# A change to a kernel

A Trainium2 kernel in raw Bass. Each change is traced through the code before it is run; then its result is given, and at the end why.

## The inputs

From the reference program:

~~~python
D_MODEL = 1024
BATCH = 1
SEQ = 256
DEPTH = 2
DEC_BATCH = 1
DEC_SEQ = 512
PAST_LEN = 128
GRID_W = 64
N_MEM = 256
BLOCK = 128
EPS = 1e-6
ROPE_THETA = 10000.0
NEG_INF = -1e30
A_HEADS = 8
A_KV_HEADS = 2
A_HEAD_DIM = 64
A_GROUP = A_HEADS // A_KV_HEADS
A_Q = A_HEADS * A_HEAD_DIM
A_KV = A_KV_HEADS * A_HEAD_DIM
B_HEADS = 8
B_Q_RANK = 384
B_KV_RANK = 256
B_NOPE = 64
B_ROPE = 32
B_V = 64
B_QK = B_NOPE + B_ROPE
C_HEADS = 8
C_KV_HEADS = 2
C_HEAD_DIM = 64
C_GROUP = C_HEADS // C_KV_HEADS
C_WINDOW = 128
C_Q = C_HEADS * C_HEAD_DIM
C_KV = C_KV_HEADS * C_HEAD_DIM
X_HEADS = 4
X_HEAD_DIM = 64
X_Q = X_HEADS * X_HEAD_DIM
N_BRANCH = 4
N_EXPERTS = 16
EC_FACTOR = 2
D_EXPERT = 1024
A_WIDTH = A_Q + 2 * A_KV
B_WIDTH = B_Q_RANK + B_KV_RANK + B_ROPE
C_WIDTH = C_Q + 2 * C_KV
X_WIDTH = X_Q
IN_A = 0
IN_B = IN_A + A_WIDTH
IN_C = IN_B + B_WIDTH
IN_X = IN_C + C_WIDTH
IN_G = IN_X + X_WIDTH
IN_WIDTH = IN_G + N_BRANCH * D_MODEL
BR_A = 0
BR_B = BR_A + A_Q
BR_X = BR_C + C_Q
~~~

The reference program's inputs, by name, type and shape:

~~~text
x_prompt: float32 [1, 256, 1024]
x_sample: float32 [1, 512, 1024]
mem_prompt: float32 [1, 256, 1024]
mem_sample: float32 [1, 256, 1024]
norm1_g: float32 [2, 1024]
w_in: float32 [2, 1024, 6560]
a_q_norm: float32 [2, 64]
a_k_norm: float32 [2, 64]
b_q_a_norm: float32 [2, 384]
b_w_q_b: float32 [2, 384, 768]
b_kv_a_norm: float32 [2, 256]
b_w_kv_b: float32 [2, 256, 1024]
b_q_norm: float32 [2, 96]
b_k_norm: float32 [2, 96]
c_q_norm: float32 [2, 64]
c_k_norm: float32 [2, 64]
c_sink: float32 [2, 8]
x_q_norm: float32 [2, 64]
x_k_norm: float32 [2, 64]
mem_norm_g: float32 [2, 1024]
w_mem_kv: float32 [2, 1024, 512]
w_branch: float32 [2, 1792, 1024]
w_out: float32 [2, 1024, 1024]
norm2_g: float32 [2, 1024]
w_router: float32 [2, 1024, 16]
w_gate_up: float32 [2, 16, 1024, 2048]
w_down: float32 [2, 16, 1024, 1024]
~~~

## The kernel

This version passes the check below. Parts that the changes do not touch are left out, as marked.

~~~python
from contextlib import ExitStack
import concourse.bass as bass
from concourse import mybir
F32 = mybir.dt.float32
F32R = mybir.dt.float32r
U32 = mybir.dt.uint32
ALU = mybir.AluOpType
ACT = mybir.ActivationFunctionType
AX = mybir.AxisListType
P = 128
DEPTH = 2
D = 1024
KD = D // P
SEQS = [(0, 2), (2, 4)]
# ... lines 15 to 23 left out
CAP = sum(CAPS)
# ... lines 25 to 30 left out
NGATE = 16
# ... lines 32 to 40 left out
MWEIGHTS = 7
# ... lines 42 to 46 left out
class Signal:
    def __init__(self, sem, n, unit=1, lead=LEAD):
        self.sem, self.n, self.unit, self.lead = sem, n, unit, lead
    def start(self, eng):
        if self.lead:
            eng.sem_inc(self.sem, self.lead * self.unit)
    def at(self, layer, k):
        return (layer * self.n + k + 1 + self.lead) * self.unit
class Branch:
# ... lines 56 to 64 left out
    def hs(self, u):
        return sum(last for *_, last in self.units[:u])
    def last_prep(self, it):
        return self.prep0 + (it + 1) * self.nprep - 1
    def nkt(self, s):
        return 2 if self.name == "X" else SEQS[s][1]
# ... lines 71 to 77 left out
    def key_tile(self, s):
        return 2 * s if self.name == "X" else SEQS[s][0]
# ... lines 80 to 93 left out
BR = {
# ... lines 95 to 97 left out
    "X": Branch("X", 1, 4, HD, 144, 48, 12, 66, 8),
# ... lines 99 to 102 left out
def gate_plan(slots):
    cost = [n + 32 for _, _, n in GPARTS for _ in range(3 * KD)]
    steps = [(i, m) for i in range(4) for m in range(3 * KD)]
    plan, done, spent = [[] for _ in range(slots)], {}, 0
# ... lines 107 to 125 left out
PER = {"A": 12, "B": 12, "C": 8, "X": 12}
FRONT = {"A": 5, "B": 0, "C": 5, "X": 7}
FIRST = {"A": 1, "B": 1, "C": 2, "X": 1}
HI_AT = {12: (1, 3, 5, 7), 8: (0, 2, 3, 5)}
LO_AT = {12: (2, 4, 6, 8), 8: (1, 3, 4, 6)}
def gate_of(name, it):
    return {"A": 2 * it, "B": 4 + it, "C": 8 + 3 * it, "X": 14}[name]
# ... lines 133 to 137 left out
def build(nc, x_in, mem_in, w, gains, tables, y_prompt, y_sample):
    ctx = ExitStack()
    with ctx:
        def sb(name, shape, dt=F32):
            return ctx.enter_context(nc.sbuf_tensor(name, shape, dt))
        signals = []
        def sig(name, n, unit=1, lead=LEAD):
            s = Signal(ctx.enter_context(nc.semaphore(name)), n, unit, lead)
            signals.append(s)
            return s
# ... lines 148 to 339 left out
        def m_weight(w):
            raw, hi = w % 2, 2 + w % 2
            k = 2 if w == MWEIGHTS - 1 else 4
            return tuple(t.rearrange("p (k n) -> p k n", k=k) for t in (mw_raw[:, raw, :], mw_r[:, hi, :], mw_r[:, raw, :]))
        def o_parts(b):
            return ((o_raw0, o_hi0, o_lo0), (o_raw1, o_hi1, o_lo1), (o_raw0, o_hi0, o_lo0), (oX, oX_hi, oX_lo))[b]
        O_PART0 = (0, 4, 10, 8)
# ... lines 347 to 373 left out
        bank = [ctx.enter_context(nc.psum_tensor(f"bank{i}", [P, 512], F32)) for i in range(8)]
        def row_bank(i, h):
            return bank[(0 if i < MT + 2 else 4) + 2 * (i % 2) + h]
        def row_turned_to(i, hi):
            if i < MT:
                return (memT_hi if hi else memT_lo), slice(i * P, (i + 1) * P)
            return (hT_hi if hi else hT_lo), slice((i - MT) * P, (i - MT + 1) * P)
# ... lines 381 to 390 left out
        passed = {e: ctx.enter_context(nc.semaphore(f"passed_{e}")) for e in ("act", "pool", "pe", "dve", "sp")}
# ... lines 392 to 420 left out
        bc_root = sig("bc_root", 1)
        bc_done = sig("bc_done", 1)
        pq_done = sig("pq_done", NPREP)
        prep_t = sig("prep_t", 74)
        prep_ev = sig("prep_ev", 74)
        prep_lo = sig("prep_lo", 32)
        x_twice = sig("x_twice", 1)
        bw_in = [dma_sig(f"bw_in{i}", 4) for i in range(2)]
        bp_mm = sig("bp_mm", 24)
        bp_ev = sig("bp_ev", 24)
        sc_mm = sig("sc_mm", 168)
        sc_max = sig("sc_max", 168)
        c_bias = sig("c_bias", 48)
        p_exp = sig("p_exp", 168)
        p_rec = sig("p_rec", 168)
        p_norm = sig("p_norm", 168)
        p_turn = sig("p_turn", 168)
        p_ev = sig("p_ev", 168)
        p_lo = sig("p_lo", 168)
        v_hi = sig("v_hi", 9)
        v_lo = sig("v_lo", 9)
        pv_mm = sig("pv_mm", 56)
        o_half = sig("o_half", 56)
        o_ev = sig("o_ev", 56)
        o_out = dma_sig("o_out", 12)
        o_in = [dma_sig(f"o_in{i}", 1) for i in range(3)]
        fg_mm = sig("fg_mm", 4 * NGATE)
        fg_ev = sig("fg_ev", 4 * NGATE)
        fg_out = [dma_sig(f"fg_out{i}", 2 * NGATE) for i in range(2)]
        mw_in = [dma_sig(f"mw_in{i}", 4 - i) for i in range(2)]
        mw_hi = sig("mw_hi", 3 + MWEIGHTS)
        mw_lo = sig("mw_lo", 3 + MWEIGHTS)
        oc_hi = sig("oc_hi", 14)
        oc_lo = sig("oc_lo", 14)
        g_in = [dma_sig(f"g_in{i}", 4) for i in range(2)]
        g_sig = sig("g_sig", 32)
        br_mm = sig("br_mm", 64)
        br_ev = sig("br_ev", 64)
        acc_made = sig("acc_made", 20)
        acc_own = sig("acc_own", 4)
        mt_hi = sig("mt_hi", KD)
        mt_lo = sig("mt_lo", KD)
        wo_in = [dma_sig(f"wo_in{i}", 1) for i in range(4)]
        wo_hi_made = sig("wo_hi_made", 4)
        wo_lo_made = sig("wo_lo_made", 4)
        x_in2 = dma_sig("x_in2", 1)
        out_mm = sig("out_mm", 12)
        out_ev = sig("out_ev", 12)
        r2_root = sig("r2_root", 6)
        xg_made = sig("xg_made", 12)
        r2_inv = sig("r2_inv", 6)
        r2_normed = sig("r2_normed", 5)
        h_last = sig("h_last", 1)
        x_out = dma_sig("x_out", 5)
        x_last = sig("x_last", 1, 16, 0)
        h_out = [dma_sig(f"h_out{i}", 3) for i in range(2)]
        r2_turn = sig("r2_turn", 12)
        r2_ev = sig("r2_ev", 12)
        rl_mm = sig("rl_mm", 6)
        rl_max = sig("rl_max", 6)
        rl_exp = sig("rl_exp", 6)
        rl_aff = sig("rl_aff", 6)
        aff_t = sig("aff_t", 2)
# ... lines 484 to 507 left out
        def z_part(j, hi):
            if j in (3, 4):
                return (z_hi if hi else z_lo)[:, j - 3, :]
            if j == 7:
                return z_hi[:, 0 if hi else 1, :]
            return (whi if hi else wlo)[:, j % 2, :]
        def z_columns(g, k, hi):
            j = next(j for j, (n, k0, k1) in Z_PIECES.items() if n == g and k0 <= k < k1)
            i, width = k - Z_PIECES[j][1], Z_COLS[g][1]
            return z_part(j, hi)[:, i * width:(i + 1) * width]
# ... lines 518 to 538 left out
        def v_raw(br, it):
            if br.name == "B":
                return VS[:].rearrange("p t (h c) -> p t h c", h=2)
            if br.name == "X":
                return mkv[:, :, 4 * HD:8 * HD].rearrange("p t (h c) -> p t h c", h=4)
            return Z[:, 2, :, (2 + it) * HD:(3 + it) * HD]
        def o_of(br, h, s):
            t0, nt = SEQS[s]
            r, c = slice(h % 2 * HD, (h % 2 + 1) * HD), slice(t0 * P, (t0 + nt) * P)
            if br.name == "X":
# ... lines 549 to 552 left out
        def v_parts(br):
            return {"B": VLB, "X": VLX}[br.name] if br.name in "BX" else VL2
        def v_index(br, it):
            return {"A": 0, "B": 2, "C": 6, "X": 8}[br.name] + it
# ... lines 557 to 575 left out
        def _(sp):
# ... lines 577 to 607 left out
            for l in range(DEPTH):
# ... lines 609 to 690 left out
                sp.sem_inc(passed["sp"], 1)
                sp.wait_ge(prep_t.sem, prep_t.at(l, BR["X"].last_prep(0)))
                def load_o(b):
                    sp.dma_start(o_parts(b)[0][:], o_rows[4 * b * P:4 * (b + 1) * P, :].rearrange("(k p) n -> p k n", p=P))\
                      .then_inc(o_in[b].sem, 16)
                def load_branch(w):
                    src = kpn(lay(w_branch, l))
                    src = src[:, 4 * (w // 2):4 * (w // 2) + 4, w % 2 * 512:(w % 2 + 1) * 512] if w < 6 else src[:, 12:14, :]
                    sp.dma_start(m_weight(w)[0], src).then_inc(mw_in[w % 2].sem, 16)
# ... lines 700 to 716 left out
                for i in range(2):
                    sp.wait_ge(fg_out[i].sem, fg_out[i].at(l, 2 * NGATE - 1))
                    sp.sem_inc(passed["sp"], 1)
# ... lines 720 to 724 left out
                for p in range(6):
                    sp.wait_ge(br_mm.sem, br_mm.at(l, 8 * p + 7))
                    if p + 2 < MWEIGHTS:
# ... lines 728 to 757 left out
                for i, t in enumerate(TILES):
                    if i == NT - 1:
                        sp.wait_ge(out_mm.sem, out_mm.at(l, 11))
                        for n in range(3):
                            load_half_m(n, 0, m_in_half[n])
                        load_pair_m(l * NE, 3)
                        continue
                    sp.wait_ge(r2_normed.sem, r2_normed.at(l, i))
                    sp.dma_start(x_rows(l, t), X2[:, t, :]).then_inc(x_out.sem, 16)
                    sp.dma_start(h_rows[t * P:(t + 1) * P, :], H2[:, i % 2, :]).then_inc(h_out[i % 2].sem, 16)
                sp.wait_ge(xs_in.sem, xs_in.at(l, 0))
                for n in range(3):
                    load_half_m(n, 1, m_in_pair[n])
                for i in range(4):
                    load_down(l * NE, i)
                with sp.Fori(0, NE - 1) as e:
                    m_loads(e)
            sp.wait_ge(x_out.sem, x_out.at(DEPTH - 1, 4))
            sp.wait_ge(x_last.sem, x_last.at(DEPTH - 1, 0))
            sp.wait_ge(y_done.sem, y_done.at(DEPTH - 1, NE - 1))
        @block.gpsimd
        def _(pool):
            start_signals(pool, 0)
            pool.memset(ones[:], 1.0)
            pool.memset(eps_t[:], EPS)
            pool.drain()
            pool.affine_select(out=ident[:], in_=ones[:], compare_op=ALU.is_equal, fill=0.0, base=0,
                               pattern=[[-1, P]], channel_multiplier=1).then_inc(s_cst, 1)
# ... lines 786 to 791 stand in the diff
                    pool.wait_ge(p_rec.sem, p_rec.at(l, br.unit0 + it * nu + u))
                    pool.sem_inc(passed["pool"], 1)
# ... lines 794 to 799 stand in the diff
                        norm_p(l, BR[name], it)
                        if name == "C" and it == 0:
                            for t in range(MT):
                                ins = pool.tensor_copy(KX[:, t, :, :].rearrange("p h (c d) -> p h c d", c=2),
                                                       mkv[:, t, 0:4 * HD].rearrange("p (h d) -> p h d", h=4)
                                                       .unsqueeze(2).to_broadcast([P, 4, 2, HD]))
                            ins.then_inc(x_twice.sem, 1)
                norm_p(l, BR["X"], 0)
                for i in [*range(16), 16, 18, 20, 22]:
                    c = i % 8
                    pool.wait_ge(br_ev.sem, br_ev.at(l, 17 + 2 * i))
                    pool.tensor_tensor(mT[:, c, :], mT[:, c, :], gp[:, i % 2, :], ALU.add).then_inc(acc_made.sem, 1)
                def gather(e, col):
                    pool.tensor_copy(ig[:], idxT[:, bass.ds(col, 1)]).then_inc(ig_ok.sem, 1)
                    pool.wait_ge(ig_ok.sem, ig_ok.at(l, e - 1))
                    pool.sem_inc(passed["pool"], 1)
                    pool.indirect_dma_start(XS[:], None, h_rows[:, :], bass.IndirectOffsetOnAxis(ap=ig[:], axis=0))\
                        .then_inc(xs_in.sem, 16)
                pool.wait_ge(gn2_in.sem, gn2_in.at(l, 0))
                pool.sem_inc(passed["pool"], 1)
                for g in POOL_ROWS:
                    i, cols = g // 2, slice(g % 2 * 512, g % 2 * 512 + 512)
                    pool.wait_ge(h_out[i % 2].sem, h_out[i % 2].at(l, i // 2 - 1))
                    pool.sem_inc(passed["pool"], 1)
                    pool.wait_ge(out_ev.sem, out_ev.at(l, g))
                    pool.tensor_tensor(H2[:, i % 2, cols], X2[:, TILES[i], cols], g_n2[:, cols], ALU.mult).then_inc(xg_made.sem, 1)
                pool.wait_ge(out_ev.sem, out_ev.at(l, 2 * NT - 1))
                pool.dma_start(x_rows(l, TILES[NT - 1]), X2[:, TILES[NT - 1], :]).then_inc(x_last.sem, 16)
                pool.wait_ge(r2_turn.sem, r2_turn.at(l, 2 * NT - 1))
                pool.sem_inc(passed["pool"], 1)
                pool.wait_ge(r2_inv.sem, r2_inv.at(l, NT - 1))
                pool.sem_inc(passed["pool"], 1)
                i = (NT - 1) % 2
                pool.tensor_scalar(H2[:, i, :], H2[:, i, :], row_rt[:, i:i + 1], 1.0, ALU.mult, ALU.mult).then_inc(h_last.sem, 1)
                for i in range(2):
                    pool.wait_ge(h_out[i].sem, h_out[i].at(l, 2))
                    pool.sem_inc(passed["pool"], 1)
                pool.wait_ge(top_ev.sem, top_ev.at(l, 0))
                pool.sem_inc(passed["pool"], 1)
# ... lines 839 to 841 left out
                def expert(e, first, last):
                    if not last:
                        col = 1 if first else pool.snap(e + 1)
                        pool.wait_ge(xs_t.sem, xs_t.at(l, 2 * e + 1))
                        pool.sem_inc(passed["pool"], 1)
                        gather(e + 1, col)
                    if not first:
# ... lines 849 to 851 left out
                        pool.sem_inc(y_done.sem, 1)
# ... lines 853 to 855 left out
                    pool.sem_inc(passed["pool"], 1)
                    if l + 1 == DEPTH:
# ... lines 858 to 861 left out
                        pool.sem_inc(passed["pool"], 1)
                    if first:
                        pool.wait_ge(x_out.sem, x_out.at(l, 4))
                        pool.sem_inc(passed["pool"], 1)
                        pool.wait_ge(x_last.sem, x_last.at(l, 0))
                        pool.sem_inc(passed["pool"], 1)
                    pool.wait_ge(y_ev.sem, y_ev.at(l, 2 * e + 1))
                    pool.sem_inc(passed["pool"], 1)
# ... lines 870 to 878 left out
                    if last:
# ... lines 880 to 882 left out
                        pool.sem_inc(y_done.sem, 1)
# ... lines 884 to 888 left out
        def _(act):
            def hi_gemm(l, slot, k, used, last_use):
                act.wait_ge(w_in_slot[slot].sem, w_in_slot[slot].at(l, k))
                act.wait_ge(used.sem, used.at(l, last_use))
                act.activation(whi[:, slot, :], wraw[:, slot, :], ACT.Copy).then_inc(hi_made.sem, 1)
            def hi_quarter(l, i, slot, k, used, last_use, part):
                if i == 0:
                    act.wait_ge(w_in_slot[slot].sem, w_in_slot[slot].at(l, k))
                    act.sem_inc(passed["act"], 1)
                    act.wait_ge(used.sem, used.at(l, last_use))
                c = slice(i * 512, (i + 1) * 512)
                act.activation(whi[:, slot, c], wraw[:, slot, c], ACT.Copy).then_inc(hi_part.sem, 1)
            def gate_copy(l, g, i):
                n = GPARTS[i][2]
                act.wait_ge(fg_mm.sem, fg_mm.at(l, 4 * g + i))
                act.wait_ge(fg_out[i % 2].sem, fg_out[i % 2].at(l, 2 * g + i // 2 - 1))
                act.activation(fgs[:, i % 2, 0:n], gate_banks[i % 2][:, 0:n], ACT.Copy).then_inc(fg_ev.sem, 1)
            def hi_moe(l, e, pos):
# ... lines 907 to 909 left out
                act.activation(m_hi(pos), m_raw(pos), ACT.Copy).then_inc(hi_made.sem, 1)
            def row_squares(l, n):
                act.wait_ge(xin_in[n].sem, xin_in[n].at(l, 0))
                act.sem_inc(passed["act"], 1)
# ... lines 914 to 920 left out
            def mem_copy(l, g):
                c = g // MT
                act.wait_ge(mem_mm.sem, mem_mm.at(l, g))
                act.activation(mkv[:, g % MT, c * CW:(c + 1) * CW], bank[4 + (g + 2) % 4][:, 0:CW], ACT.Copy)\
                   .then_inc(mem_ev.sem, 1)
            def row_high(l, i):
                act.wait_ge(row_turned.sem, row_turned.at(l, i))
                to, c = row_turned_to(i, True)
                for h in range(2):
                    ins = act.activation(to[:, 4 * h:4 * h + 4, c],
                                         row_bank(i, h)[:].rearrange("p (k n) -> p k n", k=4), ACT.Copy)
                ins.then_inc(row_hi.sem, 1)
            def z_copy(l, g, t):
# ... lines 934 to 936 left out
                if g == 0:
                    ins = act.activation(Z[:, 0, t, :], b[:, 0:256], ACT.Copy)
                elif g == 1:
                    ins = act.activation(Z[:, 1:3, t, :], b[:].rearrange("p (c n) -> p c n", c=2), ACT.Copy)
                elif g == 2:
                    ins = act.activation(ZB[:, t, 0:416], b[:, 0:416], ACT.Copy)
                else:
                    act.activation(ZB[:, t, 416:640], b[:, 0:224], ACT.Copy)
                    ins = act.activation(krope[:, t, :], b[:, 224:256], ACT.Copy)
                ins.then_inc(z_ev.sem, 1)
            def z_high(l, j):
# ... lines 948 to 952 left out
                act.activation(z_part(j, True)[:, 0:n], wraw[:, j % 2, 0:n], ACT.Copy).then_inc(hi_made.sem, 1)
# ... lines 954 to 962 left out
            def prep_copies(l, k0, parts):
                for i, (dst, rows, cols) in enumerate(parts):
                    act.wait_ge(prep_t.sem, prep_t.at(l, k0 + i))
                    act.activation(dst, prep_banks[i % 3][0:rows, 0:cols], ACT.Copy)\
# ... lines 967 to 974 left out
                act.activation(stat[:, 0:NT], stat[:, 0:NT], ACT.Sqrt, bias=eps_t[:, 0:1], scale=1.0 / QR)
                act.activation(stat[:, NT:2 * NT], stat[:, NT:2 * NT], ACT.Sqrt, bias=eps_t[:, 0:1], scale=1.0 / KVR)\
                   .then_inc(bc_root.sem, 1)
            def cx_square(l, it, u):
                if u not in CX_AT or (it, CX_AT[u]) not in CX_PIECES:
                    return
                h = CX_AT[u]
                n = CX_PIECES.index((it, h))
                act.drain()
                act.wait_ge(cx_sum.sem, cx_sum.at(l, n - 1))
                src = cx_piece(it, h)
                act.activation(sq_c[:].rearrange("p (t n) -> p t n", t=src.shape[1]), src, ACT.Square).then_inc(cx_sq.sem, 1)
            def cx_roots(l, c):
                act.wait_ge(cx_sum.sem, cx_sum.at(l, max(n for n, (p, h) in enumerate(CX_PIECES) if p == c)))
                return act.activation(cx_stat(c), cx_stat(c), ACT.Sqrt, bias=eps_t[:, 0:1], scale=1.0 / HD)
            def out_half(l, br, it, u):
                h, s, t, last = br.units[u]
                act.wait_ge(pv_mm.sem, pv_mm.at(l, br.hs0 + it * (2 * br.heads) + br.hs(u)))
                if br.name != "X":
                    n = it * (br.heads // 2) + br.pair0 + h // 2
                    act.wait_ge(o_out.sem, o_out.at(l, n - (1 if br.name == "B" else 2)))
                act.activation(o_of(br, h, s), o_bank(h, s, slice(HD, P)), ACT.Copy).then_inc(o_half.sem, 1)
            def v_high(l, br, it):
                act.activation(v_parts(br)[:][..., 0:HD], v_raw(br, it), ACT.Copy).then_inc(v_hi.sem, 1)
            def o_high(l, b, k):
                if b < 3:
                    act.wait_ge(o_in[b].sem, o_in[b].at(l, 0))
# ... lines 1002 to 1018 stand in the diff
                per, g0 = PER[br.name], gate_of(br.name, it)
                copies = {}
                for c in range(nu // per):
                    _, done = gate_slots(br.name, c, nu // per)
                    for i in range(4):
                        copies.setdefault(c * per + done[i] + (done[i] >= 0), []).append((g0 + c, i))
                def exps(u):
                    h, s, t, last = br.units[u]
                    n = br.window(u)[1] * P
                    act.wait_ge(sc_max.sem, sc_max.at(l, u0 + u))
                    if br.name == "C":
                        n += 1
                        src = PR[:, u % 3, 0:n]
                    else:
                        act.wait_ge(p_turn.sem, p_turn.at(l, u0 + u - 3))
                        src = score_banks[u % 3][:, 0:n]
                    act.activation(PR[:, u % 3, 0:n], src, ACT.Exp, bias=nmax[:, u % 4:u % 4 + 1],
                                   accum_out=psums[:, u % 4:u % 4 + 1]).then_inc(p_exp.sem, 1)
                exps(0)
                exps(1)
                v_high(l, br, it)
                for g, i in copies.get(-1, []):
                    gate_copy(l, g, i)
                for u, (h, s, t, last) in enumerate(br.units):
                    if u >= 2 and br.units[u - 2][3]:
                        out_half(l, br, it, u - 2)
                    if u + 2 < nu:
                        exps(u + 2)
                    act.wait_ge(p_turn.sem, p_turn.at(l, u0 + u))
                    t0, _ = SEQS[s]
                    if t == t0:
                        act.wait_ge(pv_mm.sem, pv_mm.at(l, br.hs0 + it * (2 * br.heads) + br.hs(u) - 1))
                    k0, n = br.window(u)
                    act.activation(PH[:, k0:k0 + n, (t - t0) * P:(t - t0 + 1) * P],
                                   bank[3 + u % 2][:, 0:n * P].rearrange("p (k n) -> p k n", k=n), ACT.Copy)\
# ... lines 1054 to 1061 stand in the diff
                        hi_quarter(l, HI_AT[per].index(u % per), *halves[u // per])
                for u in (nu, nu + 1):
                    for g, i in copies.get(u, []):
                        gate_copy(l, g, i)
                if br.name == "B" and it == br.its - 1:
                    cx_roots(l, 3).then_inc(x_root.sem, 1)
                    act.preload_act_table(ACT.Exp)
                for u in (nu - 2, nu - 1):
                    if br.units[u][3]:
                        out_half(l, br, it, u)
            def squares_a(l):
                act.activation(sq_q, zq, ACT.Square)
                act.activation(sq_m, mkv[:, :, 0:256], ACT.Square)
                act.activation(sq_k, zk, ACT.Square).then_inc(pq_sq.sem, 1)
            def turned_ac(l, br, it):
                k0 = it * br.nprep + br.prep0
                prep_copies(l, k0, [(K2[:, 0, c:c + n], P, n) for c, n in ((0, 512), (512, 256))])
                for i in range(2, 6):
                    j, (c, n) = i // 2 - 1, ((0, 512), (512, 256))[i % 2]
                    b = prep_banks[i % 3]
                    act.wait_ge(prep_t.sem, prep_t.at(l, k0 + i))
                    act.activation(Q4[0:HD, 2 * j, c:c + n], b[0:HD, 0:n], ACT.Copy)
                    act.activation(Q4[HD:P, 2 * j + 1, c:c + n], b[HD:P, 0:n], ACT.Copy).then_inc(prep_ev.sem, 1)
            for t, name, done in ((g_mem, "mem_norm_g", row_gain_in[0]), (g_n1, "norm1_g", row_gain_in[1])):
                act.dma_start(t[:], gains[name][0:1, :].to_broadcast([P, D])).then_inc(done.sem, 16)
            start_signals(act, 2)
            act.preload_act_table(ACT.Sqrt)
            act.wait_ge(s_cst, 1)
            for l in range(DEPTH):
                if l == 0:
# ... lines 1092 to 1097 left out
                    def first_high(h, loaded, value, done):
                        act.wait_ge(loaded, value)
                        c = slice(h * SLOT // 2, (h + 1) * SLOT // 2)
                        act.activation(whi[:, 0, c], wraw[:, 0, c], ACT.Copy).then_inc(done, 1)
# ... lines 1102 to 1148 left out
                for it in range(BR["A"].its):
# ... lines 1150 to 1152 left out
                    attend(l, BR["A"], it, [[(1, 4, z_mm, 3 * NT - 1, 0), (0, 5, fg_mm, 3, 1)],
                                            [(1, 5, fg_mm, 7, 2), (0, 6, fg_mm, 11, 3)]][it])
                prep_copies(l, B_CPREP0, [(cT[:, k, c:c + n], P, n) for k in range(5) for c, n in ((0, 512), (512, 256))])
                br = BR["B"]
                for i2 in range(br.its // 2):
                    for sub in range(2):
                        it = i2 * 2 + sub
                        hi_gemm(l, 1, it + 6, fg_mm, it * 4 + 15)
                        for t in range(NT):
# ... lines 1162 to 1164 left out
                            act.activation(QS[:, t * 2 * BQK:(t + 1) * 2 * BQK], b[:, 0:2 * BQK], ACT.Copy)
                            act.activation(KS[:, t * 2 * BQK:(t + 1) * 2 * BQK].rearrange("p (h c) -> p h c", h=2)[:, :, 0:HD],
                                           kv[:, :, 0:HD], ACT.Copy)
                            act.activation(VS[:, t, :].rearrange("p (h c) -> p h c", h=2), kv[:, :, HD:2 * HD], ACT.Copy)\
# ... lines 1169 to 1173 left out
                        for t in range(NT):
                            act.wait_ge(z_mm.sem, z_mm.at(l, it * NT + (ZX * NT + t)))
                            act.sem_inc(passed["act"], 1)
                            act.activation(Z[:, it, t, :], bank[3 + t % 3][:, 0:256], ACT.Copy)\
# ... lines 1178 to 1187 left out
                for it in range(BR["C"].its):
                    turned_ac(l, BR["C"], it)
                    attend(l, BR["C"], it, [((m + 20) % 2, (m + 20) // 2, fg_mm, 4 * (6 + m) + 3, 7 + m)
                                            for m in range(3 * it + 1, 3 * it + 4)])
                br = BR["X"]
                act.wait_ge(o_out.sem, o_out.at(l, 10))
                act.sem_inc(passed["act"], 1)
                for i, (kind, n, *half) in enumerate(X_PARTS):
                    b = prep_banks[i % 3]
                    act.wait_ge(prep_t.sem, prep_t.at(l, br.prep0 + i + int(X_PARTS[i] == ("Q", 1, 0))))
                    if kind == "K":
                        act.activation(xk(n, 0), b[:], ACT.Copy).then_inc(prep_ev.sem, 1)
                        continue
                    c, w = ((0, 512), (512, 256))[half[0]]
                    act.activation(xq[2 * n][0:HD, c:c + w], b[0:HD, 0:w], ACT.Copy)
                    act.activation(xq[2 * n + 1][HD:P, c:c + w], b[HD:P, 0:w], ACT.Copy).then_inc(prep_ev.sem, 1)
                attend(l, br, 0, [(1, 13, fg_mm, 4 * 13 + 3, 14)])
                def weight_high(w, used):
                    act.wait_ge(mw_in[w % 2].sem, mw_in[w % 2].at(l, w // 2))
                    act.sem_inc(passed["act"], 1)
                    act.wait_ge(used.sem, used.at(l, 4 * 15 + 3 if w == 1 else 8 * (w - 2) + 7))
                    raw, hi, _ = m_weight(w)
                    act.activation(hi, raw, ACT.Copy).then_inc(mw_hi.sem, 1)
                def out_high(q):
                    act.wait_ge(wo_in[q].sem, wo_in[q].at(l, 0))
                    act.sem_inc(passed["act"], 1)
                    act.wait_ge(br_mm.sem, br_mm.at(l, 31 if q < 2 else 47))
                    if q < 2:
                        ins = act.activation((wo_hi0, wo_hi1)[q][:], wo_raw(q), ACT.Copy)
                    else:
                        for h in range(2):
                            ins = act.activation(((wo_hi2a, wo_hi2b), (wo_hi3a, wo_hi3b))[q - 2][h][:],
                                                 wo_raw(q)[:, 2 * h:2 * h + 2, :], ACT.Copy)
                    ins.then_inc(wo_hi_made.sem, 1)
                def merged_high(c):
# ... lines 1223 to 1226 left out
                    act.sem_inc(passed["act"], 1)
                    act.activation(mT_hi[:, c, :], mT[:, c, :], ACT.Copy).then_inc(mt_hi.sem, 1)
                for p in range(MSTEPS):
# ... lines 1230 to 1232 left out
                    if p + 1 < MWEIGHTS:
                        weight_high(p + 1, br_mm if p else fg_mm)
                    if p in (0, 2):
                        for k in range(4):
                            o_high(l, (1, None, 2)[p], k)
                    if p == 1:
                        for k in range(2):
                            o_high(l, 3, k)
# ... lines 1241 to 1258 left out
                def turned_high(t, h):
                    act.wait_ge(rl_mm.sem, rl_mm.at(l, t - 1))
                    act.wait_ge(r2_turn.sem, r2_turn.at(l, 2 * t + h))
                    act.activation(H2T[:, 4 * h:4 * h + 4, :], bank[4 + h][:].rearrange("p (k n) -> p k n", k=4),
                                   ACT.Copy).then_inc(r2_ev.sem, 1)
                mean_square(0)
                for t in range(NT):
# ... lines 1266 to 1274 left out
                    if t < NT - 1:
                        act.wait_ge(r2_inv.sem, r2_inv.at(l, t))
                        act.activation(H2[:, t % 2, :], H2[:, t % 2, :], ACT.Copy, scale=row_rt[:, t % 2:t % 2 + 1])\
# ... lines 1278 to 1282 left out
                    if t == NSAMPLE - 1:
                        act.wait_ge(aff_t.sem, aff_t.at(l, 0))
                        act.activation(affT[:, SEQS[1][0] * P:NTOK], bank[7][0:NE, :], ACT.Copy).then_inc(aff_ev.sem, 1)
# ... lines 1286 to 1289 left out
                for pos in range(AHEAD):
                    act.wait_ge(m_in_half[pos].sem, m_in_half[pos].at(l, 0))
                    act.wait_ge(m_used.sem, m_used.at(l, pos - WSLOTS))
                    act.activation(m_hi(pos), m_raw(pos), ACT.Copy).then_inc(hi_made.sem, 1)
                def part_copies(l, turned, k, b, dst, done):
                    act.wait_ge(turned.sem, turned.at(l, k))
                    act.activation(dst, bank[b][:, 0:4 * CAP].rearrange("p (k n) -> p k n", k=4), ACT.Copy)\
                       .then_inc(done.sem, 1)
                act.wait_ge(x_out.sem, x_out.at(l, 4))
                act.sem_inc(passed["act"], 1)
                act.wait_ge(x_last.sem, x_last.at(l, 0))
                act.sem_inc(passed["act"], 1)
# ... lines 1302 to 1314 left out
                def expert(e, last):
                    for pos in range(MPOS):
# ... lines 1317 to 1331 left out
                        if pos in (10, 11):
# ... lines 1333 to 1335 left out
                            act.sem_inc(passed["act"], 1)
                            act.wait_ge(m_used.sem, m_used.at(l, MPOS * e + pos))
                            act.sem_inc(passed["act"], 1)
                            gate = valT[:, bass.ds(ex, 1)] if not last else valT[:, ex:ex + 1]
                            act.activation(YS[:, i * 512:(i + 1) * 512], bank[4 + i][0:CAP, :], ACT.Copy, scale=gate)\
# ... lines 1341 to 1348 left out
        def _(dve):
# ... lines 1350 to 1372 left out
            def row_low(l, i):
                dve.wait_ge(row_hi.sem, row_hi.at(l, i))
                (lo, c), (hi, _) = row_turned_to(i, False), row_turned_to(i, True)
                for h in range(2):
                    ins = dve.tensor_tensor(lo[:, 4 * h:4 * h + 4, c],
                                            row_bank(i, h)[:].rearrange("p (k n) -> p k n", k=4),
                                            hi[:, 4 * h:4 * h + 4, c], ALU.subtract)
# ... lines 1380 to 1392 left out
            def inv_roots(l, k, parts):
                dve.wait_ge(pq_sq.sem, pq_sq.at(l, k))
                for c, n, size, src in parts:
                    ins = dve.tensor_reduce(stat[:, c:c + n], src, AX.X, ALU.add)
# ... lines 1397 to 1432 left out
            def norms_a(l, between):
                dve.wait_ge(pq_sq.sem, pq_sq.at(l, PREP_A))
                dve.tensor_reduce(stat[:, 0:48], sq_q.rearrange("p r (g d) -> p (r g) d", d=HD), AX.X, ALU.add)
                dve.tensor_reduce(stat_m[:], sq_m.rearrange("p t (g d) -> p (t g) d", d=HD), AX.X, ALU.add)
                dve.tensor_reduce(stat[:, 48:60], sq_k.rearrange("p t (g d) -> p (t g) d", d=HD), AX.X, ALU.add)\
# ... lines 1438 to 1456 left out
            def cx_norm(l, it, u):
                if u - 1 in CX_AT and (it, CX_AT[u - 1]) in CX_PIECES:
# ... lines 1459 to 1462 left out
                    dve.tensor_reduce(stat_c[:, c:c + 12], sq_c[:].rearrange("p (g d) -> p g d", d=HD), AX.X, ALU.add)\
# ... lines 1464 to 1492 left out
            def double_keys(name):
                for h in range(2):
                    dve.tensor_copy(k_twice[name][h].rearrange("p t (c d) -> p t c d", c=2),
                                    Z[:, 2, :, h * HD:(h + 1) * HD].unsqueeze(2).to_broadcast([P, NT, 2, HD]))
            def bc_norm(l, t):
                if t == 0:
                    dve.wait_ge(bc_root.sem, bc_root.at(l, 0))
                    dve.reciprocal(stat[:, 0:2 * NT], stat[:, 0:2 * NT])
                    dve.drain()
                dve.scalar_tensor_tensor(out=ZB[:, t, 0:QR], in0=ZB[:, t, 0:QR], scalar=stat[:, t:t + 1],
                                         in1=g_bc[:, 0:QR], op0=ALU.mult, op1=ALU.mult)
                dve.scalar_tensor_tensor(out=ZB[:, t, QR:QR + KVR], in0=ZB[:, t, QR:QR + KVR],
                                         scalar=stat[:, NT + t:NT + t + 1], in1=g_bc[:, QR:QR + KVR],
                                         op0=ALU.mult, op1=ALU.mult)
                if t == NT - 1:
                    dve.drain().then_inc(bc_done.sem, 1)
            def low_ac(l, br, it, i):
                k0 = it * br.nprep + br.prep0
                c, n = ((0, 512), (512, 256))[i % 2]
                b = prep_banks[i % 3]
                dve.wait_ge(prep_ev.sem, prep_ev.at(l, k0 + i))
                if i < 2:
                    dve.tensor_tensor(K2[:, 1, c:c + n], b[:, 0:n], K2[:, 0, c:c + n], ALU.subtract)\
                       .then_inc(prep_lo.sem, 1)
                    return
                j = i // 2 - 1
                dve.tensor_tensor(Q4[HD:P, 2 * j, c:c + n], b[0:HD, 0:n], Q4[0:HD, 2 * j, c:c + n], ALU.subtract)
                dve.tensor_tensor(Q4[0:HD, 2 * j + 1, c:c + n], b[HD:P, 0:n], Q4[HD:P, 2 * j + 1, c:c + n], ALU.subtract)\
                   .then_inc(prep_lo.sem, 1)
            def o_low(l, b, k):
                dve.wait_ge(oc_hi.sem, oc_hi.at(l, O_PART0[b] + k))
                raw, hi, lo = o_parts(b)
                dve.tensor_tensor(lo[:, k, :], raw[:, k, :], hi[:, k, :], ALU.subtract).then_inc(oc_lo.sem, 1)
            def merge_low(l, u):
                if u in (14, 16, 18, 20):
                    i = (u - 14) // 2
# ... lines 1529 to 1535 stand in the diff
                u0 = br.unit0 + it * nu
                per = PER[br.name]
                if br.name == "C":
                    c = it * 4
                    dve.tensor_copy(it_slope[:], slopes[:, bass.ds(c, 4)])
                    dve.tensor_copy(it_sink[:], sinks[:, bass.ds(c, 4)])
                    dve.drain()
                def biased(u):
                    h, s, t, last = br.units[u]
                    k0, n = br.window(u)
                    n *= P
                    dve.wait_ge(sc_mm.sem, sc_mm.at(l, u0 + u))
                    dve.wait_ge(p_turn.sem, p_turn.at(l, u0 + u - 3))
                    o = (3 - (t - SEQS[s][0]) + k0) * P
                    dve.tensor_copy(PR[:, u % 3, n:n + 1], it_sink[:, h:h + 1])
                    dve.scalar_tensor_tensor(out=PR[:, u % 3, 0:n], in0=ndist[:, o:o + n], scalar=it_slope[:, h:h + 1],
                                             in1=score_banks[u % 3][:, 0:n], op0=ALU.mult, op1=ALU.add).then_inc(c_bias.sem, 1)
                def top(u):
                    n = br.window(u)[1] * P + 1
                    dve.wait_ge(c_bias.sem, c_bias.at(l, it * nu + u))
                    dve.tensor_reduce(nmax[:, u % 4:u % 4 + 1], PR[:, u % 3, 0:n], AX.X, ALU.max, negate=True)\
                       .then_inc(sc_max.sem, 1)
                def maxima(u):
                    n = br.window(u)[1] * P
                    dve.wait_ge(sc_mm.sem, sc_mm.at(l, u0 + u))
                    dve.tensor_reduce(nmax[:, u % 4:u % 4 + 1], score_banks[u % 3][:, 0:n], AX.X, ALU.max, negate=True)\
                       .then_inc(sc_max.sem, 1)
# ... lines 1563 to 1588 left out
                for u, (h, s, t, last) in enumerate(br.units):
# ... lines 1590 to 1612 left out
                    if br.name == "X":
# ... lines 1614 to 1625 left out
            for l in range(DEPTH):
# ... lines 1627 to 1689 left out
                        dve.drain().then_inc(krope_in.sem, 1)
                        n = 2 * NT * BQK
                        inv_roots(l, it + PREP_BP,
                                  [(0, 24, BQK, SQ[:, 0:2 * n].rearrange("p (g d) -> p g d", d=BQK))])
                        for i, T in enumerate((QS, KS)):
                            by_stat(T[:, 0:n].unsqueeze(1), 12 * i, 1, 12, BQK)
                        dve.drain()
                        for i, T in enumerate((QS, KS)):
                            by_gain(T[:, 0:n].unsqueeze(1), g_b[:, i, :], 1, 12, BQK)
                        dve.drain()
                        rope_b(QS, 0)
                        rope_b(KS, 768)
                        dve.drain().then_inc(pq_done.sem, 1)
                        attend(l, br, it, [(0, it + 4)])
                for it in range(BR["C"].its):
                    if it == 0:
                        dve.tensor_scalar(PH[:, 0, 256:512], ndist[:, 0:256], 0.0, None, ALU.mult)
                        dve.tensor_scalar(PL[:, 0, 256:512], ndist[:, 0:256], 0.0, None, ALU.mult)
                    attend(l, BR["C"], it, [((m + 20) % 2, 7 + m) for m in range(3 * it + 1, 3 * it + 4)])
                for i, (kind, n, *half) in enumerate(X_PARTS):
                    b = prep_banks[i % 3]
                    dve.wait_ge(prep_ev.sem, prep_ev.at(l, BR["X"].prep0 + i))
                    if kind == "K":
                        dve.tensor_tensor(xk(n, 1), b[:], xk(n, 0), ALU.subtract).then_inc(prep_lo.sem, 1)
                        continue
                    c, w = ((0, 512), (512, 256))[half[0]]
                    even, odd = xq[2 * n], xq[2 * n + 1]
# ... lines 1717 to 1722 stand in the diff
                    dve.tensor_tensor(lo, raw, hi, ALU.subtract).then_inc(mw_lo.sem, 1)
                def out_low(q):
                    dve.wait_ge(wo_hi_made.sem, wo_hi_made.at(l, q))
                    for h in range(2):
                        k = slice(2 * h, 2 * h + 2)
                        hi = ((wo_hi0[:, k], wo_hi1[:, k])[q] if q < 2 else
                              ((wo_hi2a, wo_hi2b), (wo_hi3a, wo_hi3b))[q - 2][h][:])
                        ins = dve.tensor_tensor(wo_lo(q)[:, k, :], wo_raw(q)[:, k, :], hi, ALU.subtract)
                    ins.then_inc(wo_lo_made.sem, 1)
                def merged_low(c):
                    dve.wait_ge(mt_hi.sem, mt_hi.at(l, c))
                    dve.tensor_tensor(mT_lo[:, c, :], mT[:, c, :], mT_hi[:, c, :], ALU.subtract).then_inc(mt_lo.sem, 1)
                for p in range(MSTEPS):
                    for i in range(4):
                        dve.wait_ge(g_sig.sem, g_sig.at(l, 4 * p + i))
                        n0, c = 4 * (p - 2) + i, 4 * (p % 2) + i
                        own = p >= 6 and c % 2 == 1
                        for h, (t0, n) in enumerate(((256, 512), (0, 256))):
                            q = 8 * p + 2 * i + h
                            dve.wait_ge(br_mm.sem, br_mm.at(l, q))
                            if own and c >= 3:
                                dve.wait_ge(acc_own.sem, acc_own.at(l, c // 2 - 1))
                            elif p >= 2:
                                dve.wait_ge(acc_made.sem, acc_made.at(l, 15 + c // 2 if p >= 6 and c >= 2 else n0 - 2))
                            out = mT[:, c, t0:t0 + n] if p < 2 else gp[:, n0 % 2, t0:t0 + n]
                            dve.tensor_tensor(out, G[:, p % 2, i, t0:t0 + n], bank[q % 8][:, 0:n], ALU.mult).then_inc(br_ev.sem, 1)
                        if own:
                            dve.wait_ge(br_ev.sem, br_ev.at(l, 8 * p + 2 * i + 1))
                            dve.tensor_tensor(mT[:, c, :], mT[:, c, :], gp[:, 1, :], ALU.add).then_inc(acc_own.sem, 1)
                        if i == 0 and p + 1 < MWEIGHTS:
                            weight_low(p + 1)
                        if p == 0:
                            o_low(l, 1, i)
                        if p == 1 and i >= 2:
                            o_low(l, 3, i - 2)
                        if p == 2 and i >= 2:
                            o_low(l, 2, 2 * i - 4)
                            o_low(l, 2, 2 * i - 3)
# ... lines 1761 to 1783 left out
                def affinity(i):
                    dve.wait_ge(rl_mm.sem, rl_mm.at(l, i))
                    dve.tensor_reduce(rst[:, i, 0:1], bank[6][:, 0:NE], AX.X, ALU.max, negate=True)
# ... lines 1787 to 1853 left out
                def low_parts(hi_done, k, b, dst, hi, done):
                    dve.wait_ge(hi_done.sem, hi_done.at(l, k))
                    dve.tensor_tensor(dst, bank[b][:, 0:4 * CAP].rearrange("p (k n) -> p k n", k=4), hi, ALU.subtract)\
# ... lines 1857 to 1891 left out
        def _(pe):
# ... lines 1893 to 1903 left out
            def group3(out, t, slot, width, hi=hT_hi, lo=hT_lo, ks=range(KD)):
# ... lines 1905 to 1907 left out
                for k in ks:
                    ins = product3(out, hi[:, k, c], lo[:, k, c], wh[:, k, :], wl[:, k, :], k == 0, k == KD - 1)
# ... lines 1910 to 1929 left out
            def gate_part(l, g, i, m, j):
# ... lines 1931 to 1940 left out
                if m == 3 * KD - 1:
                    ins.then_inc(fg_mm.sem, 1)
            def attend(l, br, it, j0):
# ... lines 1944 to 1949 left out
                def scores(u):
# ... lines 1951 to 1958 left out
                    if br.name == "X":
# ... lines 1960 to 2026 left out
            for l in range(DEPTH):
# ... lines 2028 to 2068 left out
                pe.sem_inc(passed["pe"], 1)
# ... lines 2070 to 2097 left out
                br = BR["X"]
                pe.wait_ge(x_twice.sem, x_twice.at(l, 0))
                pe.sem_inc(passed["pe"], 1)
                for i, (kind, n, *half) in enumerate(X_PARTS):
# ... lines 2102 to 2112 left out
                    if i:
                        for part, m in gate_slots("X", 0, 2)[0][i - 1 - FRONT["X"]]:
                            gate_part(l, gate_of("X", 0), part, m, 26)
                attend(l, br, 0, 26)
                for p in range(MSTEPS):
                    b, w = p // 2, min(p, MWEIGHTS - 1)
                    nk = 2 if b == 3 else 4
                    pe.wait_ge(mw_lo.sem, mw_lo.at(l, 3 + w))
                    pe.wait_ge(oc_lo.sem, oc_lo.at(l, O_PART0[b] + nk - 1))
                    _, wh, wl = m_weight(w)
                    _, oh, ol = o_parts(b)
                    for i in range(4):
                        c = slice((i if b < 3 else 4 * (p % 2) + i) * P, (i + 1 if b < 3 else 4 * (p % 2) + i + 1) * P)
                        for h, (t0, n) in enumerate(((256, 512), (0, 256))):
                            q = 8 * p + 2 * i + h
                            pe.wait_ge(br_ev.sem, br_ev.at(l, q - 8))
                            if q == 5:
                                pe.wait_ge(o_ev.sem, o_ev.at(l, 55))
                                pe.sem_inc(passed["pe"], 1)
                            if q == 6:
                                pe.wait_ge(fg_ev.sem, fg_ev.at(l, 4 * NGATE - 1))
                                pe.sem_inc(passed["pe"], 1)
# ... lines 2135 to 2169 left out
                def turn_affinities(s):
                    i0, n = (NSAMPLE, NT - NSAMPLE) if s == 0 else (0, NSAMPLE)
                    pe.wait_ge(rl_aff.sem, rl_aff.at(l, i0 + n - 1))
                    pe.sem_inc(passed["pe"], 1)
# ... lines 2174 to 2211 left out
                pe.sem_inc(passed["pe"], 1)
# ... lines 2213 to 2228 left out
                def expert(e, last):
                    pe.wait_ge(xs_lo.sem, xs_lo.at(l, 2 * e + 1))
                    for pos in range(MPOS):
                        pe.wait_ge(lo_made.sem, lo_made.at(l, m_lo_index(e, pos)))
                        wh, wl = m_hi(pos), m_lo(pos)
                        if pos < 8:
                            if pos % 4 == 0:
                                pe.wait_ge(act_ok.sem, act_ok.at(l, 2 * e + (pos // 4 - 2)))
                            out, hi, lo, half = bank[pos // 2][0:CAP, :], xsT_hi, xsT_lo, pos % 2
                        else:
# ... lines 2239 to 2243 left out
                            out, hi, lo = bank[4 + i][0:CAP, :], aT_hi, aT_lo
                        for k in range(4):
                            kk = half * 4 + k
                            ins = product3(out, hi[:, kk, :], lo[:, kk, :], wh[:, k, :], wl[:, k, :],
# ... lines 2248 to 2265 left out
def shape_tables():
# ... lines 2267 to 2274 left out
    pos = np.concatenate([np.arange(n * P) for _, n in SEQS])
# ... lines 2276 to 2286 left out
def kernel(**inputs):
# ... lines 2288 to 2304 left out
    outs = [nc.dram_tensor(f"out_{i}_dram", (1, n * P, D), _mybir.dt.float32, kind="ExternalOutput").ap()
            for i, (_, n) in enumerate(SEQS)]
# ... lines 2307 to 2309 left out
~~~

## The check

Each version is built for the chip and then run in the instruction-level simulator with its race detector on. The run must end, and the outputs must be finite and agree with the reference within bounds. A version can fail by a data race, a semaphore race, a deadlock, NaN or inf, wrong values, a read of memory that it has not written, or a refusal by the build. The simulator fills memory that was never written with NaN and refuses most reads of bytes that still belong to an earlier tile.

## Change 1, to the kernel above

~~~diff
--- before.py
+++ after.py
@@ -786,6 +786,23 @@
             pool.wait_ge(xin_in[4].sem, (LEAD + 1) * 16)
             for t, src in ((cosB, "cosB"), (sinB, "sinB"), (ndist, "ndist"), (slopes, "slopes")):
                 pool.dma_start(t[:], tables[src]).then_inc(s_tab, 16)
+            def merge_high(l, u):
+                if u in (13, 15, 17, 19):
+                    i = (u - 13) // 2
+                    if i == 0:
+                        pool.wait_ge(mw_in[0].sem, mw_in[0].at(l, 0))
+                        pool.sem_inc(passed["pool"], 1)
+                        pool.wait_ge(fg_mm.sem, fg_mm.at(l, 4 * 14 + 3))
+                        pool.sem_inc(passed["pool"], 1)
+                    raw, hi, _ = m_weight(0)
+                    pool.tensor_copy(hi[:, i, :], raw[:, i, :]).then_inc(mw_hi.sem, 1)
+                if u in (14, 16, 18, 23):
+                    i = min(3, (u - 14) // 2)
+                    if i == 0:
+                        pool.wait_ge(o_in[0].sem, o_in[0].at(l, 0))
+                        pool.sem_inc(passed["pool"], 1)
+                    raw, hi, _ = o_parts(0)
+                    pool.tensor_copy(hi[:, i, :], raw[:, i, :]).then_inc(oc_hi.sem, 1)
             def norm_p(l, br, it):
                 nu = len(br.units)
                 for u, (h, s, t, last) in enumerate(br.units):
@@ -794,6 +811,8 @@
                     n = br.window(u)[1] * P
                     pool.tensor_scalar(PR[:, u % 3, 0:n], PR[:, u % 3, 0:n], prec[:, u % 4:u % 4 + 1], 1.0,
                                        ALU.mult, ALU.mult).then_inc(p_norm.sem, 1)
+                    if br.name == "X":
+                        merge_high(l, u)
             for l in range(DEPTH):
                 for name in "ABC":
                     for it in range(BR[name].its):
@@ -1002,17 +1021,6 @@
                     act.sem_inc(passed["act"], 1)
                 raw, hi, _ = o_parts(b)
                 act.activation(hi[:, k, :], raw[:, k, :], ACT.Copy).then_inc(oc_hi.sem, 1)
-            def merge_high(l, u):
-                if u in (13, 15, 17, 19):
-                    i = (u - 13) // 2
-                    if i == 0:
-                        act.wait_ge(mw_in[0].sem, mw_in[0].at(l, 0))
-                        act.sem_inc(passed["act"], 1)
-                        act.wait_ge(fg_mm.sem, fg_mm.at(l, 4 * 14 + 3))
-                    raw, hi, _ = m_weight(0)
-                    act.activation(hi[:, i, :], raw[:, i, :], ACT.Copy).then_inc(mw_hi.sem, 1)
-                if u in (14, 16, 18, 21):
-                    o_high(l, 0, (u - 14) // 2)
             def attend(l, br, it, halves):
                 nu = len(br.units)
                 u0 = br.unit0 + it * nu
@@ -1054,8 +1062,6 @@
                        .then_inc(p_ev.sem, 1)
                     if br.name == "B":
                         cx_square(l, it, u)
-                    if br.name == "X":
-                        merge_high(l, u)
                     for g, i in copies.get(u, []):
                         gate_copy(l, g, i)
                     if u % per in HI_AT[per] and u // per < len(halves):
@@ -1529,7 +1535,7 @@
                     dve.wait_ge(mw_hi.sem, mw_hi.at(l, i))
                     raw, hi, lo = m_weight(0)
                     dve.tensor_tensor(lo[:, i, :], raw[:, i, :], hi[:, i, :], ALU.subtract).then_inc(mw_lo.sem, 1)
-                if u in (15, 17, 19, 22):
+                if u in (15, 17, 19):
                     o_low(l, 0, (u - 15) // 2)
             def attend(l, br, it, quarters):
                 nu = len(br.units)
@@ -1717,6 +1723,7 @@
                     dve.tensor_tensor(even[HD:P, c:c + w], b[0:HD, 0:w], even[0:HD, c:c + w], ALU.subtract)
                     dve.tensor_tensor(odd[0:HD, c:c + w], b[HD:P, 0:w], odd[HD:P, c:c + w], ALU.subtract).then_inc(prep_lo.sem, 1)
                 attend(l, BR["X"], 0, [(1, 14)])
+                o_low(l, 0, 3)
                 def weight_low(w):
                     dve.wait_ge(mw_hi.sem, mw_hi.at(l, 3 + w))
                     raw, hi, lo = m_weight(w)
~~~

### Trace

1. Hunks in order.
 - Hunk 1 adds `merge_high` to the Pool block. It copies `m_weight(0)` raw to hi with `mw_hi` increments at u = 13, 15, 17, 19. It copies `o_parts(0)` raw to hi with `oc_hi` increments at u = 14, 16, 18, 23. It waits on `mw_in[0]`, `fg_mm` and `o_in[0]`.
 - Hunk 2 calls it in `norm_p` after the `p_norm` increment when the branch is X.
 - Hunk 3 removes ACT's `merge_high`, whose o part ran at 14, 16, 18, 21.
 - Hunk 4 removes its call.
 - Hunk 5 cuts DVE's `o_low(l, 0, ...)` list to 15, 17, 19.
 - Hunk 6 puts `o_low(l, 0, 3)` after DVE's X attend.

2. Counts. `sc_mm` has 168 and X starts at 144, so X has 24 units, u = 0..23. On Pool, `mw_hi` gets i = 0, 1, 2, 3 at 13, 15, 17, 19. For `oc_hi`, u = 14, 16, 18 give i = 0, 1, 2, and u = 23 gives min(3, 9 // 2 = 4) = 3. Four increments each, as before. ACT's remaining `mw_hi` increments are weights 1 to 6, total 10 = 3 + MWEIGHTS. ACT's remaining `oc_hi` increments are 4 + 2 + 4 = 10, total 14. The totals agree with the signals, so no wait lacks increments.

3. Operand legality. raw and hi are the tiles ACT copied between, and DVE takes both as SBUF inputs beside SBUF outputs. `m_weight` and `o_parts` give partition-first views, and the slices `[:, i, :]` are the former ones. No PSUM operand reaches Pool, which the PSUM page of the Trainium skill forbids. The declarations of these tiles are left out; nothing printed makes the copy illegal.

4. Can Pool's new waits close a cycle? At u = 13 Pool has issued `p_norm(13)` and then waits for `fg_mm.at(l, 59)`, the last part of gate 14. `gate_of("X", 0)` is 14 and PER is 12, so gate 14 belongs to units before 12 and to the front slots. PE can turn those units with the `p_norm` values already given. ACT's gate copies for gate 14 stand at positions no later than 12, and need `p_turn` up to that unit. Nothing printed in that chain needs `p_norm(14)`. The SP waits before the loads of `mw_raw` and `o_raw0` are partly left out; the printed one is `prep_t` of X's last prep, which comes before attention. No cycle is visible.

5. DVE against Pool. DVE's mw parts at 14, 16, 18, 20 want copies made at 13, 15, 17, 19. Its o parts at 15, 17, 19 want copies made at 14, 16, 18. Each Pool copy needs `p_rec` only of its own earlier unit, which DVE has supplied by then. The last one, i = 3, is made at u = 23 and wanted after DVE's attend, when `p_rec(23)` is out. So no deadlock comes from the moved `o_low`.

6. Memory behind the waits. `mw_in[0]` and `o_in[0]` still cover the raw reads, and `fg_mm` 59 covers the gate's use of its weight slot. The base of `o_hi0` and its earlier users are left out, so whether ACT's program order used to protect it cannot be settled here.

7. Two semaphores now have two incrementing engines. First `mw_hi`: can ACT's `weight_high(1)` increment before Pool's fourth? ACT leaves X's attend after `p_turn.at(l, u0 + 23)`. PE's turn of unit 23 must follow the normalised probabilities of unit 23, which come from Pool's `tensor_scalar` with `p_norm`. That Pool instruction stands after the copy of u = 19 in the same queue. The GPSIMD page states that each core starts instruction N+1 only after its share of N, and that completion needs all eight cores. So `p_norm(23)` complete means the u = 19 copy is done on every core. ACT's fifth `mw_hi` increment is therefore ordered after Pool's fourth, and `weight_low(1)`, waiting for `mw_hi.at(l, 4)`, is sound.

8. Now `oc_hi`, with the same question. Pool at u = 23 issues the `tensor_scalar` with `p_norm(23)` first, and only then `merge_high(l, 23)`, the copy of o part 3. The chain of step 7 runs from `p_norm(23)`, so it does not include this copy. ACT passes `p_turn(23)`, does the last `p_ev` copy and `out_half`, then enters `for p in range(MSTEPS)`. At p = 0 it runs `weight_high(1, fg_mm)`, waiting on `mw_in[1]` and `fg_mm` 63, then `o_high(l, 1, 0)`. That waits on `o_in[1]` and increments `oc_hi`. None of these printed waits names anything Pool does after `p_norm(23)`.

9. Could PE or DVE order it? PE's first branch product waits `oc_lo.at(l, O_PART0[0] + 3)`, which needs DVE's `o_low(l, 0, 3)`. ACT at p = 0 does not wait for `br_mm`: `weight_high` takes `fg_mm` when p is 0. Pool's next instructions wait on `br_ev`, later still. Lines 1230 to 1232 of ACT and SP's lines 700 to 716 and 720 to 724 are left out; a wait there on `br_mm` before part 1 would order the two, but none is shown.

10. Values. Leave LEAD and the layer base out. Before u = 23 Pool has given 3. Then Pool's fourth increment and ACT's `o_high(l, 1, 0)` increment are concurrent. DVE's `o_low(l, 0, 3)` waits for `oc_hi.at(l, 0 + 3)`, value 4. Either increment can meet it. If ACT's arrives first, DVE subtracts with `hi[:, 3, :]` while Pool may still be writing it. The next waits, `o_low(l, 1, i)` for values 5 to 8, are loose in the same way. Before the change all increments came from ACT in its strict FIFO, with part 3 at u = 21, so value 4 meant part 3.

11. Does elapsed time close it? ACT has weight and output copies to do first, so Pool may usually finish earlier. That is likelihood, not an ordering edge; the race concerns what can satisfy the wait.

12. Weighing. Counts, operands and the visible deadlock paths hold, and `mw_hi` is ordered through `p_norm(23)`. The last `oc_hi` increment sits behind that hand-off and competes with ACT's first increment for output part 1. The forecast is a semaphore race on `oc_hi` at the wait of `o_low(l, 0, 3)`, with a possible data race on `o_hi0` as its consequence. The remaining doubt is the left-out waits of ACT and SP.

Verdict before the run: it fails with a semaphore race (chance of passing: 17 in 100).

### Result

The version failed with a semaphore race.

~~~text
SemaphoreRace: Activation (I-4338) increments semaphore 192:oc_hi from 20 to 21 and is not ordered after DVE (I-8969)'s wait for it >= 20, which can be met by Pool (I-1534) (incremented it to 20) and also by this update: on hardware the wait may pass after either.
~~~

## Trying a fix

Steps 8 and 10 found it. Wait >= 20 is DVE's `o_low(l, 0, 3)`; Pool's 20 is the u = 23 copy, issued behind `p_norm(23)`; Activation's 20 to 21 is `o_high(l, 1, 0)`. The copy must precede `p_norm(23)` in Pool's queue.

~~~diff
--- before.py
+++ after.py
@@ -797,5 +797,5 @@
                     raw, hi, _ = m_weight(0)
                     pool.tensor_copy(hi[:, i, :], raw[:, i, :]).then_inc(mw_hi.sem, 1)
-                if u in (14, 16, 18, 23):
+                if u in (14, 16, 18, 22):
                     i = min(3, (u - 14) // 2)
                     if i == 0:
~~~

At u = 22, `min(3, 4)` still selects part 3, so the count stays four. The copy now completes before `p_norm(23)`, whose hand-off through `p_turn(23)` orders every later `oc_hi` increment of ACT behind it. That holds although DVE's wait stays after its attend. Pool gains no wait, so a new deadlock is unlikely. The risk is an earlier write into part 3 of `o_hi0`, whose base is left out, or a fault hidden behind this one. Chance of passing: 85 in 100.

The patched version passed the check.

The pass confirms the order through `p_norm(23)`; the patched version was not run on a chip. The patch cures the fault: DVE's fourth wait now counts an increment that precedes ACT's. It gives up only the copy's place behind the last normalisation and keeps the move to Pool. "The copy must precede `p_norm(23)`" is too strong: a semaphore that only Pool increments would also do. No other printed place needs mending.

## Why change 1 failed

The deciding rule is the message's: an increment that a wait did not count but that can also meet it is safe only if ordered after the wait or after the increments it counted. Formerly ACT made all 14 increments in FIFO order. On a chip, DVE could subtract `hi[:, 3, :]` before Pool has written it, since the architecture page of the Trainium skill orders engines only through semaphores; harm is possible, not run.

The trace in hindsight. The forecast of a semaphore race was right. Steps 8 to 10 decided it. Step 5 weighs `p_rec` alone: the copy at u = 13 also waits for `mw_in[0]` and `fg_mm`, which steps 4 and 6 take up, and that at u = 14 for `o_in[0]`. Step 4 placed gate 14 without the printed slot plan, and steps 3, 6 and 9 rested on left-out lines. The result settles step 9's doubt: no hidden wait ordered the pair. The data race on `o_hi0` that step 12 called possible was not reported, and the patched version passed. Step 7's ordering of `mw_hi` was not contradicted; the patched version leaves it as it was.

To carry over. When some increments of a counting semaphore move to another engine, check that the old engine's next increment is ordered after the new engine's last one, or after the wait that counts that last one. A hand-off issued after the last increment, on a compute instruction or a drain of the same engine, gives the first order; an increment issued just after the hand-off has no order from it and needs another edge.
